# A change to a kernel

A Trainium2 kernel in Tile for eight cores. Each change is traced through the code before it is run; then its result is given, and at the end why.

## The inputs

From the reference program:

~~~python
D_MODEL = 1024
BATCH = 1
SEQ = 256
DEPTH = 2
CHUNK = 64
Q_BLOCK = 128
ROPE_THETA = 500000.0
EPS = 1e-6
A_HEADS = 4
A_HEAD_DIM = 128
A_ROT = A_HEAD_DIM // 4
IDX_HEADS = 8
IDX_DIM = 64
IDX_ROT = IDX_DIM // 4
TOPK_MAX = 256
B_HEADS = 4
B_NOPE = 128
B_ROPE = 64
B_V = 128
B_Q_RANK = 256
B_KV_RANK = 128
C_HEADS = 4
C_HEAD_DIM = 128
C_LEFT_CHUNKS = 8
C_BAND = (C_LEFT_CHUNKS + 1) * CHUNK
REL_CLIP = 128
N_BRANCH = 3
A_QW = A_HEADS * A_HEAD_DIM
B_OUT = B_HEADS * B_V
C_W = C_HEADS * C_HEAD_DIM
IN_SIZES = (A_QW, A_HEAD_DIM, A_HEAD_DIM, IDX_HEADS * IDX_DIM, IDX_DIM, IDX_HEADS,
            B_Q_RANK, B_KV_RANK, B_ROPE, C_W, C_W, C_W, N_BRANCH * D_MODEL)
N_IN = (A_QW + 2 * A_HEAD_DIM + IDX_HEADS * IDX_DIM + IDX_DIM + IDX_HEADS
        + B_Q_RANK + B_KV_RANK + B_ROPE + 3 * C_W + N_BRANCH * D_MODEL)
N_GROUPS = 4
EXPERTS_PER_GROUP = 8
N_EXPERTS = N_GROUPS * EXPERTS_PER_GROUP
TOP_K_EXPERT = 2
D_EXPERT = 256
_drawn_inputs = setup_float32
def setup_float32(seed: int = 0) -> dict:
    key = jax.random.key(0)
    ks = jax.random.split(key, 24)
    L = DEPTH
    f32 = jnp.float32
    def nrm(k, shape, fan):
        return jax.random.normal(k, shape, f32) * (fan ** -0.5)
    def gain(k, shape):
        return 1.0 + 0.05 * jax.random.normal(k, shape, f32)
    return {
        "x": jax.random.normal(ks[0], (BATCH, SEQ, D_MODEL), f32),
        "attn_norm_g": gain(ks[1], (L, D_MODEL)),
        "w_in": nrm(ks[2], (L, D_MODEL, N_IN), D_MODEL),
        "b_q_norm_g": gain(ks[3], (L, B_Q_RANK)),
        "b_w_uq": nrm(ks[4], (L, B_Q_RANK, B_HEADS * (B_NOPE + B_ROPE)), B_Q_RANK),
        "b_kv_norm_g": gain(ks[5], (L, B_KV_RANK)),
        "b_w_ukv": nrm(ks[6], (L, B_KV_RANK, B_HEADS * (B_NOPE + B_V)), B_KV_RANK),
        "c_rel_bias": 0.2 * jax.random.normal(ks[7], (L, C_HEADS, 2 * REL_CLIP + 1), f32),
        "w_proj_a": nrm(ks[8], (L, A_QW, D_MODEL), A_QW),
        "w_proj_b": nrm(ks[9], (L, B_OUT, D_MODEL), B_OUT),
        "w_proj_c": nrm(ks[10], (L, C_W, D_MODEL), C_W),
        "w_out": nrm(ks[11], (L, D_MODEL, D_MODEL), D_MODEL),
        "ffn_norm_g": gain(ks[12], (L, D_MODEL)),
        "w_group": nrm(ks[13], (L, D_MODEL, N_GROUPS), D_MODEL),
        "b_group": 0.01 * jax.random.normal(ks[14], (L, N_GROUPS), f32),
        "w_router": nrm(ks[15], (L, D_MODEL, N_EXPERTS), D_MODEL),
        "b_router": 0.01 * jax.random.normal(ks[16], (L, N_EXPERTS), f32),
        "w_gate": nrm(ks[17], (L, N_EXPERTS, D_MODEL, D_EXPERT), D_MODEL),
        "w_up": nrm(ks[18], (L, N_EXPERTS, D_MODEL, D_EXPERT), D_MODEL),
        "w_down": nrm(ks[19], (L, N_EXPERTS, D_EXPERT, D_MODEL), D_EXPERT),
        "final_norm_g": gain(ks[20], (D_MODEL,)),
    }
def setup_float32(seed=0):
    import zlib
    import numpy as np
    out = dict(_drawn_inputs(seed))
    spreads = {}
    factors = {'b_q_norm_g': 4.706, 'b_group': 2.835}
    for name, (base, spread) in spreads.items():
        noise = np.random.default_rng([zlib.crc32(name.encode()), seed]).standard_normal(out[name].shape)
        drawn = base * np.exp(spread * noise) if base else spread * noise
        out[name] = __import__('jax').numpy.asarray(drawn.astype(out[name].dtype))
    for name, factor in factors.items():
        out[name] = (out[name] * factor).astype(out[name].dtype)
    return out
def setup_inputs():
    return {k: jnp.asarray(v).astype(jnp.bfloat16) for k, v in setup_float32(0).items()}
~~~

## The kernel

This version passes the check below. Parts that the changes do not touch are left out, as marked.

~~~python
import numpy as np
import ml_dtypes
import concourse.bass as bass
from concourse import mybir
BF = mybir.dt.bfloat16
F32 = mybir.dt.float32
AF = mybir.ActivationFunctionType
OP = mybir.AluOpType
AX = mybir.AxisListType
RG = [list(range(8))]
NEG = -1e30
REPL = -3e38
# ... lines 13 to 34 left out
def _tables(period, rot):
# ... lines 36 to 38 left out
    S = np.zeros((128, 256), np.float32)
    R = np.zeros((128, 128), np.float32)
    for b in range(0, 128, period):
        for d in range(rot):
            C[b + d] = c[:, d % h]
            S[b + d] = s[:, d % h]
            if d < h:
                R[b + d + h, b + d] = -1.0
            else:
                R[b + d - h, b + d] = 1.0
    return C, S, R
def _const_tables():
    CA, SA, RA = _tables(128, 32)
    CI, SI, RI = _tables(64, 16)
    CB, SB, RB = _tables(64, 64)
# ... lines 54 to 67 left out
    for c in range(8):
# ... lines 69 to 72 left out
        o = slice(32 * c, 32 * c + 32)
        hs = slice(128 * hf, 128 * hf + 128)
# ... lines 75 to 78 left out
def kernel(tc, ins, outs):
# ... lines 80 to 87 left out
    PE, V, S, G, SY = nc.tensor, nc.vector, nc.scalar, nc.gpsimd, nc.sync
    from contextlib import ExitStack
    with ExitStack() as es:
        cp = es.enter_context(tc.sbuf_pool(name="consts", bufs=1))
        wp = es.enter_context(tc.sbuf_pool(name="weights", bufs=1))
        ap = es.enter_context(tc.sbuf_pool(name="acts", bufs=1))
        sp = es.enter_context(tc.sbuf_pool(name="small", bufs=2))
        pp = es.enter_context(tc.psum_pool(name="ps", bufs=8))
        def ps(dt=F32, n=512):
            return pp.tile([128, n], dt, name="ps", tag="ps")
        pid_s = SY.partition_id()
        pid_t = PE.partition_id()
        half_t = pid_t % 2
        pid_v = V.partition_id()
        mhalf = cp.tile([128, 2], F32, name="mhalf")
        G.memset(mhalf[:], -0.5)
# ... lines 104 to 122 left out
        def gain_tile(src, nm):
            g = cp.tile([128, 256], BF, name=nm)
            v = src.rearrange("(q f) -> q f", q=4)
            dma(out=g[:], in_=v.unsqueeze(0).broadcast_to([32, 4, 256]) if hasattr(v, "broadcast_to") else v)
            return g
        perf = cp.tile([128, 448], F32, name="perf")
        dma(out=perf[:], in_=perf_d[bass.ds(pid_s, 1)].rearrange("o p c -> (o p) c"))
# ... lines 130 to 137 left out
        W = [dict(), dict()]
        def load_attn_a(l):
# ... lines 140 to 144 left out
            wb = wp.tile([128, 8, 448], BF, name="wb", tag="wb")
            for a in (0, 4):
                dma(out=wb[:, a : a + 4, :], in_=src[:, a : a + 4, 1352:1800])
# ... lines 148 to 150 left out
            w.update(wa=wa, wb=wb, gqk=gqk)
        def load_attn_b(l):
            w = W[l]
            src = ins["w_in"][l].rearrange("(k p) c -> p k c", p=128)
            uq = wp.tile([128, 2, 192], BF, name="uq", tag="uq")
            dma(out=uq[:], in_=ins["b_w_uq"][l].rearrange("(k p) c -> p k c", p=128))
            ukv = wp.tile([128, 256], BF, name="ukv", tag="ukv")
            dma(out=ukv[:], in_=ins["b_w_ukv"][l])
            wc = wp.tile([128, 8, 3, 128], BF, name="wc", tag="wc")
            for j in range(3):
                dma(out=wc[:, :, j, :], in_=src[:, :, bass.ds(head_s * 128 + (1800 + 512 * j), 128)])
            wgl = wp.tile([128, 8, 3, 128], BF, name="wgl", tag="wgl")
            for j in range(3):
                dma(out=wgl[:, :, j, :], in_=src[:, :, bass.ds(pid_s * 128 + (3336 + 1024 * j), 128)])
            wpr = wp.tile([128, 3, 4, 128], BF, name="wpr", tag="wpr")
            for j, n in enumerate(("w_proj_a", "w_proj_b", "w_proj_c")):
                dma(out=wpr[:, j], in_=ins[n][l].rearrange("(h p) c -> p h c", p=128))
            wo = wp.tile([128, 1024], BF, name="wo", tag="wo")
            dma(out=wo[:], in_=ins["w_out"][l])
            w.update(uq=uq, ukv=ukv, wc=wc, wgl=wgl, wpr=wpr, wo=wo)
        def load_router(l):
# ... lines 172 to 176 left out
            dma(out=rb[:, 0:4], in_=ins["b_group"][l].unsqueeze(0).broadcast_to([32, 4]))
            dma(out=rb[:, 4:36], in_=ins["b_router"][l].unsqueeze(0).broadcast_to([32, 32]))
# ... lines 179 to 181 left out
        def load_moe(l):
            w = W[l]
            w["wg"], w["wu"], w["wd"] = [], [], []
            for e in range(4):
                g = wp.tile([128, 8, 256], BF, name="wg%d%d" % (l, e))
                dma(out=g[:], in_=ins["w_gate"][l, e].rearrange("(k p) c -> p k c", p=128))
                u = wp.tile([128, 8, 256], BF, name="wu%d%d" % (l, e), tag="wu%d%d" % (l if e < 3 else 0, e))
                dma(out=u[:], in_=ins["w_up"][l, e].rearrange("(k p) c -> p k c", p=128))
                w["wg"].append(g)
                w["wu"].append(u)
            for e in range(4):
                d = wp.tile([128, 2, 1024], BF, name="wd%d%d" % (l, e), tag="wd%d" % e)
                dma(out=d[:], in_=ins["w_down"][l, e].rearrange("(k p) c -> p k c", p=128))
                w["wd"].append(d)
# ... lines 196 to 199 left out
        dma(out=per[:], in_=per_d[bass.ds(pid_s, 1)].rearrange("o p c -> (o p) c"))
# ... lines 201 to 203 left out
        for l in range(2):
# ... lines 205 to 207 left out
            dma(out=ext_d[l, 384:512].unsqueeze(1), in_=rel[:, 256:257].broadcast_to([128, 1]))
# ... lines 209 to 211 left out
        for l in range(2):
            for jt in range(2):
                a = ext_d[l, bass.ds(half_s * 128 + jt * 128, 255)]
                a = bass.AP(a.tensor, a.offset, [[1, 128], [1, 128]])
# ... lines 216 to 224 left out
        ident, RI, RA, sel4, RB = (early[:, 128 * j : 128 * j + 128] for j in range(5))
# ... lines 226 to 230 left out
        cBo, sBo = perf[:, 128:160], perf[:, 160:192]
# ... lines 232 to 235 left out
        V.tensor_copy(identf[:], ident)
# ... lines 237 to 239 left out
        G.tensor_copy(RIf[:], RI)
        RAf = cp.tile([128, 128], F32, name="RAf")
        G.tensor_copy(RAf[:], RA)
        RBf = cp.tile([128, 128], F32, name="RBf")
        G.tensor_copy(RBf[:], RB)
        sel4f = cp.tile([128, 128], F32, name="sel4f")
        G.tensor_copy(sel4f[:], sel4)
        onesf = cp.tile([128, 128], F32, name="onesf")
        G.memset(onesf[:], 1.0)
        ones = cp.tile([128, 128], BF, name="ones")
        G.memset(ones[:], 1.0)
        mean = cp.tile([128, 2], F32, name="mean")
        G.memset(mean[:, 0:1], 1.0 / 256)
        G.memset(mean[:, 1:2], 1.0 / 128)
        eps = cp.tile([128, 1], F32, name="eps")
        G.memset(eps[:], 1e-6)
        def rms_scale(x):
            junk = sp.tile([128, 256], BF, name="junk", tag="junk")
            ss = sp.tile([128, 1], F32, name="ss", tag="ss")
# ... lines 259 to 261 left out
            v = sp.tile([128, 1], F32, name="v", tag="v")
            V.tensor_scalar(v[:], p[:, 0:1], 1.0 / 1024, 1e-6, OP.mult, OP.add)
            r = sp.tile([128, 1], F32, name="r", tag="r")
            G.tensor_tensor(r[:], v[:], mhalf[:, 0:1], OP.pow)
            return r
        def token_rms(pT):
            xsq = ap.tile([128, 256], BF, name="xsq")
            S.activation(xsq[:], pT[:, 0:256], AF.Square)
            p = ps()
            for b in range(2):
                for q in range(4):
                    PE.matmul(p[0:32, 0:1], lhsT=xsq[:, 128 * b + q : 128 * b + 128 : 4], rhs=ones[:, 0:1], start=b + q == 0, stop=b * q == 3)
            v = sp.tile([32, 1], F32, name="v32", tag="v32")
            V.tensor_scalar(v[:], p[0:32, 0:1], 1.0 / 1024, 1e-6, OP.mult, OP.add)
            r = sp.tile([32, 1], F32, name="r32", tag="r32")
            G.tensor_tensor(r[:], v[:], mhalf[0:32, 0:1], OP.pow)
            return r
        def x_transposed(rp):
            pT = ps()
            for b in range(2):
                o = pT[:, 128 * b : 128 * b + 128]
                PE.matmul(o, lhsT=x_own[:, 128 * b : 128 * b + 128], rhs=identf[:], start=True, stop=rp is None)
                if rp is not None:
                    for j in range(8):
                        PE.matmul(o, lhsT=rp[:, j, 128 * b : 128 * b + 128], rhs=ident, start=False, stop=j == 7)
            return pT
        def add_own(rp):
            pa = ps()
            for j in range(8):
# ... lines 291 to 298 stand in the diff
            def send(self, pairs):
                sem = self.cc.sems[self.at]
                self.at += 1
                n = 0
                for o, i, kw in pairs:
                    n += self.cc.remote_dma_broadcast_einops(o, i, remote_sem=sem, **kw)
                return sem, n, [o for o, _, _ in pairs]
            def recv(self, sent_):
                sem, n, bufs = sent_
                self.cc.wait_inc(sem, n, acquire=bufs)
            def close(self):
                self.cm.__exit__(None, None, None)
        def smax(sps, scale):
            m = sp.tile([128, 1], F32, name="m", tag="m")
            V.tensor_reduce(m[:], sps, axis=AX.X, op=OP.max)
            nm = sp.tile([128, 1], F32, name="nm", tag="nm")
            V.tensor_scalar(nm[:], m[:], -scale, None, OP.mult)
            ef = ap.tile([128, 256], F32, name="ef", tag="ef", bufs=2)
            z = sp.tile([128, 1], F32, name="z", tag="z")
            S.activation(ef[:], sps, AF.Exp, bias=nm[:], scale=scale, accum_out=z[:])
            return ef, z
        def snorm(efz, act):
            ef, z = efz
            rz = sp.tile([128, 1], F32, name="rz", tag="rz")
            V.reciprocal(rz[:], z[:])
            e = ap.tile([128, 256], BF, name="e", tag="e", bufs=2)
            if act:
                S.activation(e[:], ef[:], AF.Copy, scale=rz[:])
            else:
                V.tensor_scalar(e[:], ef[:], rz[:], None, OP.mult)
            return e
        def sav(e, v_sb, dst, act):
            pt = ps(BF)
            for j in range(2):
                PE.transpose(pt[:, 128 * j : 128 * j + 128], e[:, 128 * j : 128 * j + 128], ident)
            et = ap.tile([128, 256], BF, name="et", tag="et", bufs=2)
            if act:
                S.activation(et[:], pt[:, 0:256], AF.Copy)
            else:
                V.tensor_copy(et[:], pt[:, 0:256])
            po = ps()
            for j in range(2):
                PE.matmul(po[:, 0:128], lhsT=v_sb[:, j, :], rhs=et[:, 128 * j : 128 * j + 128], start=j == 0, stop=j == 1)
# ... lines 342 to 350 stand in the diff
            w = W[l]
# ... lines 352 to 361 stand in the diff
                            gaT[l][:].rearrange("p (q b) -> p q b", b=2).unsqueeze(3).broadcast_to([128, 4, 2, 32]), OP.mult)
            hTo = ap.tile([128, 2, 8, 32], BF, name="hTo")
            S.activation(hTo[:, 0], xg[:], AF.Copy)
            V.tensor_tensor(hTo[:, 1], xg[:], hTo[:, 0], OP.subtract)
            r32 = token_rms(pT)
            def own(p, j, src, c, rows=slice(0, 128)):
                for k in range(8):
                    PE.matmul(p[rows, 64 * j : 64 * j + 64], lhsT=src[:, k, c : c + rows.stop - rows.start], rhs=hTo[:, :, k, :], start=k == 0, stop=k == 7)
            def fold(x, p, n, parts=128):
                V.tensor_reduce(x, p[:parts, 0 : 64 * n].rearrange("p (j e t) -> p j t e", j=n, e=2), axis=AX.X, op=OP.add)
            pm = ps()
            own(pm, 0, wa, 1280, slice(0, 64))
            own(pm, 0, wa, 1280, slice(64, 128))
            own(pm, 1, wa, 512)
            rd0 = sp.tile([32, 32], F32, name="rd0", tag="rd0")
            V.tensor_scalar(rd0[:], identf[0:32, 0:32], r32[:], None, OP.mult)
            prb = ps()
            PE.matmul(prb[:, 0:32], lhsT=onesf[0:32, :], rhs=rd0[:], start=True, stop=True)
            rbs = ap.tile([128, 32], F32, name="rbs")
            S.activation(rbs[:], prb[:, 0:32], AF.Copy)
            own(pm, 2, wa, 640)
            tabs = ap.tile([128, 4, 32], F32, name="tabs")
            V.tensor_tensor(tabs[:], perf[:, 0:128].rearrange("p (j t) -> p j t", j=4), rbs[:].unsqueeze(1).broadcast_to([128, 4, 32]), OP.mult)
# ... lines 385 to 387 left out
            for i_, rot in enumerate((RIf, RAf)):
                PE.matmul(pr[:, 32 * i_ : 32 * i_ + 32], lhsT=rot[:], rhs=xk[:, i_, :], start=True, stop=True)
            msa = ap.tile([128, 3, 32], F32, name="msa")
            k1 = ap.tile([128, 2, 32], F32, name="k1")
            V.tensor_tensor(k1[:], xk[:], tabs[:, 0:2], OP.mult)
            xv = ap.tile([128, 1, 32], F32, name="xv")
            V.tensor_reduce(xv[:, 0, :], pm[:, 128:192].rearrange("p (e t) -> p t e", e=2), axis=AX.X, op=OP.add)
            k2 = ap.tile([128, 2, 32], F32, name="k2")
            V.tensor_tensor(k2[:], pr[:, 0:64].rearrange("p (j t) -> p j t", j=2), tabs[:, 2:4], OP.mult)
            V.tensor_tensor(msa[:, 2, :], xv[:, 0, :], rbs[:], OP.mult)
            V.tensor_tensor(msa[:, 0:2, :], k1[:], k2[:], OP.add)
            e_a = X.send([(mra[:], msa[:], dict(repeat="R p j t -> S p j (R t)"))])
            hb = ap.tile([128, 8, 32], BF, name="hb")
            G.tensor_tensor(hb[:], xg[:], rbs[:].unsqueeze(1).broadcast_to([128, 8, 32]), OP.mult)
            e_h = X.send([(hT[:], hb[:], dict(repeat="R p k t -> S p k (R t)"))])
            X.recv(e_a)
            X.recv(e_h)
            pq = ps()
            for j in range(4):
                own(pq, j, wa, 768 + 128 * j)
            for j in range(4):
                own(pq, 4 + j, wa, 128 * j)
            xq = ap.tile([128, 2, 4, 32], F32, name="xq")
            fold(xq[:].rearrange("p g j t -> p (g j) t"), pq, 8)
# ... lines 412 to 417 stand in the diff
            for i_, rot in enumerate((RIf, RAf)):
                PE.matmul(pr[:, 128 * i_ : 128 * i_ + 128], lhsT=rot[:], rhs=cl(xq[:, i_]), start=True, stop=True)
            pw2 = ps()
            PE.matmul(pw2[:, 0:8], lhsT=sel4f[0:32, :], rhs=iwo[:], start=True, stop=True)
            q1 = ap.tile([128, 2, 4, 32], F32, name="q1", tag="q1w")
            bt = lambda t: t.unsqueeze(2).broadcast_to([128, 2, 4, 32])
            V.tensor_tensor(q1[:], xq[:], bt(tabs[:, 0:2]), OP.mult)
            q2 = ap.tile([128, 2, 4, 32], F32, name="q2")
            V.tensor_tensor(q2[:], pr[:, 0:256].rearrange("p (g j t) -> p g j t", g=2, j=4), bt(tabs[:, 2:4]), OP.mult)
            qT = ap.tile([128, 2, 4, 32], F32, name="qT")
            V.tensor_tensor(qT[:], q1[:], q2[:], OP.add)
            iqT = qT[:, 0]
            aqT = cl(qT[:, 1])
            iw8 = sp.tile([128, 2, 4], F32, name="iw8", tag="iw8")
# ... lines 432 to 443 stand in the diff
            S.activation(xr0[:], pc[0:64, 96:128], AF.Copy)
            xc = ap.tile([128, 3, 32], F32, name="xc")
            G.tensor_tensor(xc[:], xc0[:], rbs[:].unsqueeze(1).broadcast_to([128, 3, 32]), OP.mult)
            xr = ap.tile([64, 32], F32, name="xr")
            G.tensor_tensor(xr[:], xr0[:], rbs[0:64], OP.mult)
            sqc = ap.tile([128, 3, 32], F32, name="sqc")
            S.activation(sqc[:], xc[:], AF.Square)
            rel = ap.tile([128, 2, 256], F32, name="relw", tag="relwy")
            for s in range(2):
                pi = ps()
                for h4 in range(4):
                    hh = 4 * s + h4
                    b0 = 64 * (hh % 2)
                    PE.matmul(pi[32 * h4 : 32 * h4 + 32, 0:256], lhsT=iqT[b0 : b0 + 64, hh // 2, :],
                              rhs=mra[b0 : b0 + 64, 0, :], start=True, stop=True)
                V.tensor_scalar(rel[:, s, :], pi[:, 0:256], 0.0, iw2[:, s : s + 1], OP.max, OP.mult)
            pl = ps()
            PE.matmul(pl[:, 0:256], lhsT=aqT, rhs=mra[:, 1, :], start=True, stop=False)
            psc = ps()
            PE.matmul(psc[:, 0:256], lhsT=sel4f[:], rhs=rel[:, 0, :], start=True, stop=False)
            PE.matmul(psc[:, 0:256], lhsT=ident, rhs=maskA, start=False, stop=False)
            PE.matmul(psc[:, 0:256], lhsT=sel4f[:], rhs=rel[:, 1, :], start=False, stop=True)
            work = ap.tile([128, 256], F32, name="work", tag="q1w")
            cur = [psc[:, 0:256]]
            def rounds(n):
                for it in range(n):
                    m8 = sp.tile([128, 8], F32, name="m8", tag="m8")
# ... lines 471 to 476 left out
            PE.matmul(pss[0:32, 0:1], lhsT=sqc[:, 1, :], rhs=mean[:, 0:1], start=False, stop=True)
            PE.matmul(pss[0:32, 1:2], lhsT=sqc[:, 2, :], rhs=mean[:, 1:2], start=True, stop=True)
            prk = ps()
            PE.matmul(prk[0:64, 0:32], lhsT=RBf[0:64, 0:64], rhs=xr[:], start=True, stop=True)
            vq = sp.tile([32, 2], F32, name="vq", tag="vq")
            S.activation(vq[:], pss[0:32, 0:2], AF.Identity, bias=eps[0:32, :])
            rq = sp.tile([32, 2], F32, name="rq", tag="rq")
            G.tensor_tensor(rq[:], vq[:], mhalf[0:32, :], OP.pow)
            rd = ap.tile([32, 2, 32], F32, name="rd")
            for j in range(2):
                G.tensor_scalar(rd[:, j, :], identf[0:32, 0:32], rq[:, j : j + 1], None, OP.mult)
            xrp = ap.tile([64, 32], F32, name="xrp")
            S.activation(xrp[:], prk[0:64, 0:32], AF.Copy)
            hTh = hT[:, :, bass.ds(half_t * 128, 128)]
            wc = w["wc"]
            pcq = ps()
            for k in range(8):
                PE.matmul(pcq[:, 0:128], lhsT=wc[:, k, 0, :], rhs=hTh[:, k, :], start=k == 0, stop=k == 7)
            cq = ap.tile([128, 128], F32, name="cq")
            S.activation(cq[:], pcq[:, 0:128], AF.Copy, scale=128.0 ** -0.5)
            prd = ps()
            PE.matmul(prd[:, 0:64], lhsT=onesf[0:32, :], rhs=cl(rd[:]), start=True, stop=True)
            rbc = ap.tile([128, 2, 32], F32, name="rbc")
# ... lines 500 to 513 stand in the diff
            ck = ap.tile([128, 256], F32, name="ck")
            S.activation(ck[:], pk[:, 0:256], AF.Copy)
            pv = ps()
            for tt in range(2):
                for k in range(8):
                    PE.matmul(pv[:, 128 * tt : 128 * tt + 128], lhsT=hT[:, k, 128 * tt : 128 * tt + 128], rhs=wc[:, k, 2, :], start=k == 0, stop=k == 7)
            cv = ap.tile([128, 2, 128], BF, name="cv")
            S.activation(cv[:].rearrange("p a b -> p (a b)"), pv[:, 0:256], AF.Copy)
            plc = ps()
            PE.matmul(plc[:, 0:256], lhsT=cq[:], rhs=ck[:], start=True, stop=False)
            PE.matmul(plc[:, 0:256], lhsT=ident, rhs=maskB, start=False, stop=False)
            PE.matmul(plc[:, 128:256], lhsT=rel_t[l][:, 0, :], rhs=anti, start=False, stop=False)
            PE.matmul(plc[:, 0:128], lhsT=rel_t[l][:, 1, :], rhs=anti, start=False, stop=True)
            rounds(1)
# ... lines 528 to 537 stand in the diff
            av = ap.tile([128, 2, 128], BF, name="av")
            S.activation(av[:].rearrange("p a b -> p (a b)"), pvt[:, 0:256], AF.Copy)
            gt = ap.tile([128, 3, 256], F32, name="gt")
            def gate(j):
                pg = ps()
# ... lines 543 to 561 stand in the diff
            PE.matmul(pqr[0:64, 0:128], lhsT=RBf[0:64, 0:64], rhs=xqr[:], start=True, stop=True)
            r1 = ap.tile([64, 128], F32, name="r1")
            G.tensor_tensor(r1[:], xqr[:], cBh[0:64], OP.mult)
            xqs = ap.tile([64, 128], F32, name="xqs")
            S.activation(xqs[:], pqr[0:64, 0:128], AF.Copy)
            G.tensor_tensor(xqs[:], xqs[:], sBh[0:64], OP.mult)
            qr = ap.tile([64, 128], F32, name="qr")
            G.tensor_tensor(qr[:], r1[:], xqs[:], OP.add)
            rounds(1)
            ec = snorm(efc, True)
            rounds(1)
            oall = ap.tile([128, 3, 128], BF, name="oall")
# ... lines 574 to 599 stand in the diff
            if l == 0:
                G.tensor_copy(blk4f[:], blk4)
                G.tensor_copy(exp4f[:], exp4[0:32, :])
# ... lines 603 to 614 stand in the diff
                        rhs = oTa[:, :, 32 * h : 32 * h + 32]
                    else:
# ... lines 617 to 630 stand in the diff
            r32 = token_rms(pT)
            add_own(rp1)
            prt = ps()
            PE.matmul(prt[:, 0:1], lhsT=exp4f[:], rhs=r32[:], start=True, stop=True)
            rtq = sp.tile([128, 1], F32, name="rtq", tag="rtq")
            V.tensor_copy(rtq[:], prt[:, 0:1])
            plg = ps()
            for k in range(8):
# ... lines 639 to 645 stand in the diff
            V.tensor_reduce(gm[:], lg[:, 0:4], axis=AX.X, op=OP.max)
            ngm = sp.tile([32, 1], F32, name="ngm", tag="ngm")
            V.tensor_scalar(ngm[:], gm[:], -1.0, None, OP.mult)
            eg = sp.tile([32, 4], F32, name="eg", tag="eg")
            zg = sp.tile([32, 1], F32, name="zg", tag="zg")
            S.activation(eg[:], lg[:, 0:4], AF.Exp, bias=ngm[:], accum_out=zg[:])
            ohm = sp.tile([32, 4], F32, name="ohm", tag="ohm")
            V.tensor_scalar(ohm[:], lg[:, 0:4], gm[:], NEG, OP.is_lt, OP.mult)
            lem = sp.tile([32, 32], F32, name="lem", tag="lem")
            V.tensor_tensor(lem[:].rearrange("p (g e) -> p g e", g=4), lg[:, 4:36].rearrange("p (g e) -> p g e", g=4),
                            ohm[:].unsqueeze(2).broadcast_to([32, 4, 8]), OP.add)
            m8 = sp.tile([32, 8], F32, name="m8r", tag="m8r")
            V.max(m8[:], lem[:])
            nm1 = sp.tile([32, 1], F32, name="nm1", tag="nm1")
            V.tensor_scalar(nm1[:], m8[:, 0:1], -1.0, None, OP.mult)
            e2 = sp.tile([32, 1], F32, name="e2", tag="e2")
            S.activation(e2[:], m8[:, 1:2], AF.Exp, bias=nm1[:])
            ee = sp.tile([32, 32], F32, name="ee", tag="ee")
            S.activation(ee[:], lem[:], AF.Exp, bias=nm1[:])
            den = sp.tile([32, 1], F32, name="den", tag="den")
            V.scalar_tensor_tensor(den[:], e2[:], 1.0, zg[:], OP.add, OP.mult)
            rden = sp.tile([32, 1], F32, name="rden", tag="rden")
            V.reciprocal(rden[:], den[:])
            cmb = sp.tile([32, 32], F32, name="cmb", tag="cmb")
# ... lines 670 to 690 stand in the diff
            V.tensor_tensor(gm_[:], pos[:].unsqueeze(2).broadcast_to([128, 8, CAP]), iota.unsqueeze(1).broadcast_to([128, 8, CAP]), OP.is_equal)
            gw = ap.tile([128, 8, CAP], BF, name="gw")
            G.tensor_tensor(gw[:], gm_[:], c4[:].rearrange("p u e -> p (u e)").unsqueeze(2).broadcast_to([128, 8, CAP]), OP.mult)
# ... lines 694 to 738 stand in the diff
                    po = ps()
                    PE.matmul(po[:], lhsT=gwT[:, u, :], rhs=y[:, 512 * n : 512 * n + 512], start=True, stop=True)
                    if n == 0:
# ... lines 742 to 752 stand in the diff
        V.scalar_tensor_tensor(fo[:], x_own[:], r[:], g_fin[:], OP.mult, OP.mult)
        F.recv(F.send([(fa[:], fo[:], dict(repeat="R p f -> S p R f"))]))
        F.close()
        SY.dma_start(out=out[0].rearrange("(r t) (q f) -> (t q) r f", r=8, q=4), in_=fa[:])
~~~

## The check

Each version is built for the chip and then run in the instruction-level simulator with its race detector on. The run must end, and the outputs must be finite and agree with the reference within bounds. A version can fail by a data race, a semaphore race, a deadlock, NaN or inf, wrong values, a read of memory that it has not written, or a refusal by the build. The simulator fills memory that was never written with NaN and refuses most reads of bytes that still belong to an earlier tile. Tile gives a tile its slot at its first write; tiles of one tag take their slots in the order in which the code first writes them, while other ready work may be reordered; a deadlock over slots is found when the kernel is built. The race detector takes semaphore waits and drains, with what follows from them, as order. Queue order serves between TensorE's matmuls and transposes, except in the row-tile case below; on another engine it does not order a compute instruction's write after an earlier compute instruction's read, whatever the distance. It also counts as data races, when nothing orders them, two engines on one PSUM bank and 32-partition quadrant, reads included; two matmuls from different row tiles of one tiling mode into one bank and quadrant; and two Pool instructions in which different Q7 cores both read or both write the same 16 partitions, the cores being counted from each operand's start partition. A wait on an engine's compute instruction covers its earlier compute instructions. Most reads of SBUF or PSUM bytes last written under another tensor's name are refused, padding included.

## Change 1, to the kernel above

~~~diff
--- before.py
+++ after.py
@@ -291,8 +291,8 @@
                 PE.matmul(pa[:, 0:256], lhsT=ident, rhs=rp[:, j, :], start=j == 0, stop=j == 7)
             V.tensor_tensor(x_own[:], pa[:, 0:256], x_own[:], OP.add)
         class Phase:
-            def __init__(self, stream, bufs):
-                self.cm = tc.collective(replica_groups=RG, shared_outs=bufs, sems=len(bufs), stream=stream)
+            def __init__(self, stream, bufs, sems):
+                self.cm = tc.collective(replica_groups=RG, shared_outs=bufs, sems=sems, stream=stream)
                 self.cc = self.cm.__enter__()
                 self.inc = {}
                 self.at = 0
@@ -342,9 +342,7 @@
             S.activation(dst, po[:, 0:128], AF.Copy)
         ET = mybir.EngineType
         es.enter_context(tc.manual_schedule(engines={ET.PE, ET.DVE, ET.Activation, ET.SP, ET.Pool}))
-        ET = mybir.EngineType
-        es.enter_context(tc.manual_schedule(engines={ET.PE, ET.DVE, ET.Activation, ET.SP, ET.Pool}))
-        A2A = dict(rearrange="R (S j) (u f) -> S (j u) R f", sizes={"u": 8, "f": 256})
+        A2A = dict(rearrange="R (S j) (u f) -> S (j u) R f", sizes={"u": 4, "f": 256})
         cl = lambda t: t.rearrange("p j t -> p (j t)")
         rp_prev = None
         for l in range(2):
@@ -352,10 +350,11 @@
             wa, wb = w["wa"], w["wb"]
             hT = ap.tile([128, 8, 256], BF, name="hT", tag="fa")
             mra = ap.tile([128, 3, 256], F32, name="mra")
-            mrb = ap.tile([128, 4, 256], F32, name="mrb")
+            mrb = ap.tile([128, 6, 256], BF, name="mrb")
+            mrk = ap.tile([64, 256], F32, name="mrk")
             oTc = ap.tile([128, 8, 256], BF, name="oTc", tag="oTpart")
             oTa = ap.tile([128, 8, 128], BF, name="oTa")
-            X = Phase("x", [hT[:], mra[:], mrb[:], oTc[:], oTa[:]])
+            X = Phase("x", [hT[:], mra[:], mrb[:], mrk[:], oTc[:], oTa[:]], 5)
             pT = x_transposed(rp_prev)
             xg = ap.tile([128, 8, 32], F32, name="xg", tag="xgh")
             V.tensor_tensor(xg[:].rearrange("p (q b) t -> p q b t", b=2), pT[:, 0:256].rearrange("p (b t q) -> p q b t", b=2, q=4),
@@ -412,6 +411,14 @@
             pw = ps()
             for k in range(16):
                 PE.matmul(pw[0:32, 0:8], lhsT=hTo[:, k // 8, k % 8, :], rhs=wa[:, k % 8, 1344:1352], start=k == 0, stop=k == 15)
+            pc = ps()
+            def latent(j):
+                rows = slice(0, 128 if j < 3 else 64)
+                for e in range(2):
+                    for k in range(8):
+                        PE.matmul(pc[rows, 32 * j : 32 * j + 32], lhsT=wb[:, k, 128 * j : 128 * j + rows.stop], rhs=hTo[:, e, k, :], start=k + e == 0, stop=k * e == 7)
+            latent(0)
+            latent(1)
             iwo = sp.tile([32, 8], F32, name="iwo", tag="iwo")
             S.activation(iwo[:], pw[0:32, 0:8], AF.Copy)
             pr = ps()
@@ -432,12 +439,8 @@
             V.tensor_tensor(iw8[:], pw2[:, 0:8].rearrange("p (s h) -> p s h", s=2), hsel.unsqueeze(1).broadcast_to([128, 2, 4]), OP.mult)
             iw2 = sp.tile([128, 2], F32, name="iw2", tag="iw2")
             V.tensor_reduce(iw2[:], iw8[:], axis=AX.X, op=OP.add)
-            pc = ps()
-            for j in range(4):
-                rows = slice(0, 128 if j < 3 else 64)
-                for e in range(2):
-                    for k in range(8):
-                        PE.matmul(pc[rows, 32 * j : 32 * j + 32], lhsT=wb[:, k, 128 * j : 128 * j + rows.stop], rhs=hTo[:, e, k, :], start=k + e == 0, stop=k * e == 7)
+            latent(2)
+            latent(3)
             xc0 = ap.tile([128, 3, 32], F32, name="xc0")
             S.activation(cl(xc0[:]), pc[:, 0:96], AF.Copy)
             xr0 = ap.tile([64, 32], F32, name="xr0")
@@ -500,14 +503,16 @@
             S.activation(cl(rbc[:]), prd[:, 0:64], AF.Copy)
             xcg = ap.tile([128, 3, 32], F32, name="xcg")
             G.tensor_tensor(xcg[:], xc[:], w["gqk"][:].unsqueeze(2).broadcast_to([128, 3, 32]), OP.mult)
-            msb = ap.tile([128, 4, 32], F32, name="msb")
-            G.memset(msb[64:128, 3, :], 0.0)
-            G.tensor_tensor(msb[0:64, 3, :], xr[:], cBo[0:64], OP.mult)
+            msb = ap.tile([128, 6, 32], BF, name="msb")
+            msk = ap.tile([64, 32], F32, name="msk")
+            G.tensor_tensor(msk[:], xr[:], cBo[0:64], OP.mult)
             G.tensor_tensor(xrp[:], xrp[:], sBo[0:64], OP.mult)
-            G.tensor_tensor(msb[0:64, 3, :], msb[0:64, 3, :], xrp[:], OP.add)
-            G.tensor_tensor(msb[:, 0:2, :], xcg[:, 0:2, :], rbc[:, 0:1, :].broadcast_to([128, 2, 32]), OP.mult)
-            G.tensor_tensor(msb[:, 2, :], xcg[:, 2, :], rbc[:, 1, :], OP.mult)
-            X.recv(X.send([(mrb[:], msb[:], dict(repeat="R p j t -> S p j (R t)"))]))
+            G.tensor_tensor(msk[:], msk[:], xrp[:], OP.add)
+            G.tensor_tensor(xcg[:, 0:2, :], xcg[:, 0:2, :], rbc[:, 0:1, :].broadcast_to([128, 2, 32]), OP.mult)
+            G.tensor_tensor(xcg[:, 2, :], xcg[:, 2, :], rbc[:, 1, :], OP.mult)
+            G.tensor_copy(msb[:, 0:3, :], xcg[:])
+            G.tensor_tensor(msb[:, 3:6, :], xcg[:], msb[:, 0:3, :], OP.subtract)
+            X.recv(X.send([(mrb[:], msb[:], dict(repeat="R p j t -> S p j (R t)")), (mrk[:], msk[:], dict(repeat="R p t -> S p (R t)"))]))
             pk = ps()
             for k in range(8):
                 PE.matmul(pk[:, 0:256], lhsT=wc[:, k, 1, :], rhs=hT[:, k, :], start=k == 0, stop=k == 7)
@@ -528,10 +533,7 @@
             efc = smax(plc[:, 0:256], 1.0)
             if rp_prev is not None:
                 add_own(rp_prev)
-            uq = ap.tile([128, 2, 192], F32, name="uqf")
-            S.activation(uq[:], w["uq"][:], AF.Copy)
-            ukv = ap.tile([128, 256], F32, name="ukvf")
-            S.activation(ukv[:], w["ukv"][:], AF.Copy)
+            uq, ukv = w["uq"], w["ukv"]
             pvt = ps()
             for j in range(2):
                 PE.transpose(pvt[:, 128 * j : 128 * j + 128], mra[:, 2, 128 * j : 128 * j + 128], identf[:])
@@ -543,19 +545,19 @@
                 for k in range(8):
                     PE.matmul(pg[:, 0:256], lhsT=w["wgl"][:, k, j, :], rhs=hT[:, k, :], start=k == 0, stop=k == 7)
                 S.activation(gt[:, j, :], pg[:, 0:256], AF.Tanh, scale=0.5)
-            gate(2)
-            cqh = mrb[:, 0:2, bass.ds(half_t * 128, 128)]
+            cqh = mrb[:, :, bass.ds(half_t * 128, 128)]
             pn = ps()
-            for j in range(2):
-                PE.matmul(pn[0:64, 128:256], lhsT=uq[:, j, 128:192], rhs=cqh[:, j, :], start=j == 0, stop=j == 1)
-            for j in range(2):
-                PE.matmul(pn[:, 0:128], lhsT=uq[:, j, 0:128], rhs=cqh[:, j, :], start=j == 0, stop=j == 1)
+            for i_, (j, z) in enumerate(((0, 0), (1, 1), (0, 3), (1, 4))):
+                PE.matmul(pn[0:64, 128:256], lhsT=uq[:, j, 128:192], rhs=cqh[:, z, :], start=i_ == 0, stop=i_ == 3)
+            for i_, (j, z) in enumerate(((0, 0), (1, 1), (0, 3), (1, 4))):
+                PE.matmul(pn[:, 0:128], lhsT=uq[:, j, 0:128], rhs=cqh[:, z, :], start=i_ == 0, stop=i_ == 3)
             xqr = ap.tile([64, 128], F32, name="xqr")
             S.activation(xqr[:], pn[0:64, 128:256], AF.Copy)
             qn = ap.tile([128, 128], F32, name="qn")
             S.activation(qn[:], pn[:, 0:128], AF.Copy)
             pkn = ps()
-            PE.matmul(pkn[:, 0:256], lhsT=ukv[:, 0:128], rhs=mrb[:, 2, :], start=True, stop=True)
+            for z in (2, 5):
+                PE.matmul(pkn[:, 0:256], lhsT=ukv[:, 0:128], rhs=mrb[:, z, :], start=z == 2, stop=z == 5)
             kn = ap.tile([128, 256], F32, name="kn")
             S.activation(kn[:], pkn[:, 0:256], AF.Copy)
             pqr = ps()
@@ -574,26 +576,28 @@
             sav(ec, cv, oall[:, 1, :], True)
             pbv = ps()
             for tt in range(2):
-                PE.matmul(pbv[:, 128 * tt : 128 * tt + 128], lhsT=mrb[:, 2, 128 * tt : 128 * tt + 128], rhs=ukv[:, 128:256], start=True, stop=True)
+                for z in (2, 5):
+                    PE.matmul(pbv[:, 128 * tt : 128 * tt + 128], lhsT=mrb[:, z, 128 * tt : 128 * tt + 128], rhs=ukv[:, 128:256], start=z == 2, stop=z == 5)
             bv = ap.tile([128, 2, 128], BF, name="bv")
             S.activation(bv[:].rearrange("p a b -> p (a b)"), pbv[:, 0:256], AF.Copy)
             plb = ps()
             PE.matmul(plb[:, 0:256], lhsT=qn[:], rhs=kn[:], start=True, stop=False)
             PE.matmul(plb[:, 0:256], lhsT=ident, rhs=maskB, start=False, stop=False)
-            PE.matmul(plb[:, 0:256], lhsT=qr[:], rhs=mrb[0:64, 3, :], start=False, stop=True)
+            PE.matmul(plb[:, 0:256], lhsT=qr[:], rhs=mrk[:], start=False, stop=True)
             rounds(2)
             selb = ap.tile([128, 256], BF, name="selb")
             V.tensor_scalar(selb[:], work[:], -2e38, NEG, OP.is_gt, OP.mult)
             PE.matmul(pl[:, 0:256], lhsT=ident, rhs=selb[:], start=False, stop=True)
+            efa = smax(pl[:, 0:256], 128.0 ** -0.5)
             efb = smax(plb[:, 0:256], 192.0 ** -0.5)
-            efa = smax(pl[:, 0:256], 128.0 ** -0.5)
-            eb = snorm(efb, False)
             ea = snorm(efa, False)
+            eb = snorm(efb, True)
+            sav(ea, av, oall[:, 2, :], False)
+            e_o = X.send([(oTa[:], oall[:, 2, :], dict(repeat="R p f -> S p R f"))])
             sav(eb, bv, oall[:, 0, :], True)
             e_c = X.send([(oTc[:], oall[:, 0:2, :].rearrange("p a b -> p (a b)"), dict(repeat="R p f -> S p R f"))])
-            sav(ea, av, oall[:, 2, :], False)
+            X.recv(e_o)
             X.recv(e_c)
-            X.recv(X.send([(oTa[:], oall[:, 2, :], dict(repeat="R p f -> S p R f"))]))
             X.close()
             wr = ap.tile([128, 8, 36], F32, name="wr")
             G.tensor_tensor(wr[:], w["wrb"][:], gfT[l][:].unsqueeze(2).broadcast_to([128, 8, 36]), OP.mult)
@@ -603,12 +607,13 @@
             rp1 = ap.tile([128, 8, 256], BF, name="rp1", tag="rp")
             h2 = ap.tile([128, 2, 1024], BF, name="h2")
             ca = ap.tile([128, 2, 32], F32, name="ca")
-            Y = Phase("y", [rp1[:], h2[:], ca[:]])
+            Y = Phase("y", [rp1[:], h2[:], ca[:]], 4)
+            gate(0)
+            gate(2)
             gate(1)
-            gate(0)
             part = ap.tile([128, 2, 1024], BF, name="part", tag="oTpart")
             po = [ps() for _ in range(4)]
-            for n_, j in enumerate((2, 1, 0)):
+            for n_, j in enumerate((0, 2, 1)):
                 pmx = ps()
                 for h in range(4):
                     if j == 0:
@@ -617,14 +622,17 @@
                         rhs = oTc[:, 2 * h : 2 * h + 2, 128 * (j - 1) : 128 * j]
                     PE.matmul(pmx[:, 0:256], lhsT=w["wpr"][:, j, h, :], rhs=rhs, start=h == 0, stop=h == 3)
                 mx = ap.tile([128, 256], BF, name="mx%d" % j)
-                V.scalar_tensor_tensor(mx[:], gt[:, j, :], 1.0, pmx[:, 0:256], OP.add, OP.mult)
+                half = lambda t, h: t.rearrange("p (s h j) -> p h s j", s=8, h=2)[:, h]
+                for h in range(2):
+                    V.scalar_tensor_tensor(mx[:, 128 * h : 128 * h + 128].rearrange("p (s j) -> p s j", s=8), half(gt[:, j, :], h), 1.0, half(pmx[:, 0:256], h), OP.add, OP.mult)
                 for u in range(2):
                     for n in range(2):
-                        PE.matmul(po[2 * u + n][:], lhsT=mx[:, u::2], rhs=w["wo"][:, 512 * n : 512 * n + 512], start=n_ == 0, stop=n_ == 2)
+                        PE.matmul(po[2 * u + n][:], lhsT=mx[:, 128 * u : 128 * u + 128], rhs=w["wo"][:, 512 * n : 512 * n + 512], start=n_ == 0, stop=n_ == 2)
             for u in range(2):
                 S.activation(part[:, u, 0:512], po[2 * u][:], AF.Copy, scale=0.5)
                 V.tensor_scalar(part[:, u, 512:1024], po[2 * u + 1][:], 0.5, None, OP.mult)
-            Y.recv(Y.send([(rp1[:], part[:].rearrange("p u f -> p (u f)"), A2A)]))
+                e_ = Y.send([(rp1[64 * u : 64 * u + 64], part[:, u, :], A2A)])
+                Y.recv(e_)
             pT = x_transposed(rp1)
             h2T = ap.tile([128, 8, 32], F32, name="h2T", tag="xgh")
             V.tensor_copy(h2T[:].rearrange("p (q b) t -> p q b t", b=2), pT[:, 0:256].rearrange("p (b t q) -> p q b t", b=2, q=4))
@@ -639,7 +647,7 @@
                 PE.matmul(plg[0:32, 0:36], lhsT=h2T[:, k, :], rhs=wr[:, k, :], start=k == 0, stop=k == 7)
             h2b = ap.tile([128, 256], BF, name="h2b")
             V.scalar_tensor_tensor(h2b[:], x_own[:], rtq[:], g_ffn[l][:], OP.mult, OP.mult)
-            e_h2 = Y.send([(h2[:].rearrange("p u f -> p (u f)"), h2b[:], dict(repeat="R (t u) f -> S (R t) (u f)", sizes={"u": 8}))])
+            e_h2 = Y.send([(h2[:, h, :], h2b[64 * h : 64 * h + 64, :], dict(repeat="R (t u) f -> S (R t) (u f)", sizes={"u": 4})) for h in range(2)])
             lg = sp.tile([32, 36], F32, name="lg", tag="lg")
             V.scalar_tensor_tensor(lg[:], plg[0:32, 0:36], r32[:], w["rb"][:], OP.mult, OP.add)
             gm = sp.tile([32, 1], F32, name="gm", tag="gm")
@@ -670,21 +678,22 @@
             V.scalar_tensor_tensor(cmb[:], lem[:], m8[:, 1:2], ee[:], OP.is_ge, OP.mult)
             comb = ap.tile([32, 32], F32, name="comb")
             V.tensor_scalar(comb[:], cmb[:], rden[:], 0.5, OP.mult, OP.mult)
-            e_c = Y.send([(ca[:].rearrange("p u e -> p (u e)"), comb[:], dict(repeat="R (t u) e -> S (R t) (u e)", sizes={"u": 2}))])
+            e_c = Y.send([(ca[:].rearrange("p u e -> p (u e)"), comb[:], dict(repeat="R (h t) e -> S (R t) (h e)", sizes={"h": 2}))])
             Y.recv(e_h2)
             Y.recv(e_c)
             Y.close()
             rp2 = ap.tile([128, 8, 256], BF, name="rp2", tag="rp")
-            Z = Phase("z", [rp2[:]])
-            c4 = sp.tile([128, 2, 4], F32, name="c4", tag="c4")
-            V.tensor_copy(c4[:], ca[:, :, bass.ds(pid_v * 4, 4)])
+            Z = Phase("z", [rp2[:]], 2)
+            own4 = ca[:, :, bass.ds(pid_v * 4, 4)]
             sl = sp.tile([128, 2, 4], BF, name="sl", tag="sl")
-            V.tensor_scalar(sl[:], c4[:], 0.0, None, OP.is_gt)
+            V.tensor_scalar(sl[:], own4, 0.0, None, OP.is_gt)
             ppos = ps()
             PE.matmul(ppos[:, 0:8], lhsT=upper, rhs=sl[:].rearrange("p u e -> p (u e)"), start=True, stop=False)
             PE.matmul(ppos[:, 4:8], lhsT=ones[:], rhs=sl[:, 0, :], start=False, stop=True)
             off = sp.tile([128, 8], F32, name="off", tag="off")
             V.tensor_scalar(off[:], sl[:].rearrange("p u e -> p (u e)"), -10000.0, 10000.0, OP.mult, OP.add)
+            c4 = sp.tile([128, 2, 4], F32, name="c4", tag="c4")
+            V.tensor_copy(c4[:], own4)
             pos = sp.tile([128, 8], F32, name="pos", tag="pos")
             V.tensor_tensor(pos[:], ppos[:, 0:8], off[:], OP.add)
             gm_ = ap.tile([128, 8, CAP], BF, name="gsel")
@@ -694,45 +703,46 @@
             gmf = gm_[:].rearrange("p (u e) s -> p u (e s)", u=2)
             gwf = gw[:].rearrange("p (u e) s -> p u (e s)", u=2)
             hg = ap.tile([128, 8, 128], BF, name="hg")
-            for b in range(2):
+            for b in range(4):
                 ph = ps()
-                for kk in range(4):
-                    k = 4 * b + kk
+                for kk in range(2):
+                    k = 2 * b + kk
                     for u in range(2):
                         PE.matmul(ph[:, 128 * kk : 128 * kk + 128], lhsT=h2[:, u, 128 * k : 128 * k + 128], rhs=gmf[:, u, :], start=u == 0, stop=u == 1)
-                dst = hg[:, 4 * b : 4 * b + 4, :].rearrange("p k s -> p (k s)")
-                if b == 0:
-                    S.activation(dst, ph[:], AF.Copy)
+                dst = hg[:, 2 * b : 2 * b + 2, :].rearrange("p k s -> p (k s)")
+                if b % 2 == 0:
+                    S.activation(dst, ph[:, 0:256], AF.Copy)
                 else:
-                    V.tensor_copy(dst, ph[:])
-            hh = ap.tile([128, 4, 2, 32], BF, name="hh")
-            for e2_ in range(2):
-                pa, pu = ps(), ps()
-                for ei in range(2):
-                    e = 2 * e2_ + ei
-                    for (pdst, ww) in ((pa, w["wg"][e]), (pu, w["wu"][e])):
-                        for j in range(2):
-                            c0 = 64 * ei + 32 * j
-                            for k in range(8):
-                                PE.matmul(pdst[:, c0 : c0 + 32], lhsT=ww[:, k, 128 * j : 128 * j + 128], rhs=hg[:, k, 32 * e : 32 * e + 32], start=k == 0, stop=k == 7)
-                th = ap.tile([128, 128], F32, name="th", bufs=2)
-                S.activation(th[:], pa[:, 0:128], AF.Tanh, scale=0.5)
-                tt_ = ap.tile([128, 128], F32, name="tt_", bufs=2)
-                V.scalar_tensor_tensor(tt_[:], th[:], 1.0, pa[:, 0:128], OP.add, OP.mult)
-                V.tensor_tensor(hh[:, 2 * e2_ : 2 * e2_ + 2].rearrange("p e j s -> p (e j s)"), tt_[:], pu[:, 0:128], OP.mult)
+                    V.tensor_copy(dst, ph[:, 0:256])
+            pgu = ps()
+            for i_, ww in enumerate((w["wg"], w["wu"])):
+                for k in range(8):
+                    for e in range(4):
+                        PE.matmul(pgu[32 * e : 32 * e + 32, 256 * i_ : 256 * i_ + 256], lhsT=hg[:, k, 32 * e : 32 * e + 32], rhs=ww[e][:, k, :],
+                                  start=k == 0, stop=k == 7, tile_position=(0, 32 * e))
+            th = ap.tile([128, 256], F32, name="th")
+            S.activation(th[:], pgu[:, 0:256], AF.Tanh, scale=0.5)
+            V.scalar_tensor_tensor(th[:], th[:], 1.0, pgu[:, 0:256], OP.add, OP.mult)
+            hh = ap.tile([128, 256], BF, name="hh")
+            V.tensor_tensor(hh[:], th[:], pgu[:, 256:512], OP.mult)
             pst = ps(BF)
             for u in range(2):
                 PE.transpose(pst[:, 128 * u : 128 * u + 128], gwf[:, u, :], ident)
             gwT = ap.tile([128, 2, 128], BF, name="gwT")
             S.activation(gwT[:].rearrange("p u s -> p (u s)"), pst[:, 0:256], AF.Copy)
-            py = [ps(), ps()]
-            for e in range(4):
-                for n in range(2):
-                    for j in range(2):
-                        PE.matmul(py[n][32 * e : 32 * e + 32, :], lhsT=hh[:, e, j, :], rhs=w["wd"][e][:, j, 512 * n : 512 * n + 512], start=j == 0, stop=j == 1, tile_position=(0, 32 * e))
+            pht = ps(BF)
+            for j in range(2):
+                PE.transpose(pht[:, 128 * j : 128 * j + 128], hh[:, 128 * j : 128 * j + 128], ident)
+            hhT = ap.tile([128, 2, 128], BF, name="hhT")
+            V.tensor_copy(hhT[:].rearrange("p j s -> p (j s)"), pht[:, 0:256])
             y = ap.tile([128, 1024], BF, name="y", tag="relwy")
-            S.activation(y[:, 0:512], py[0][:], AF.Copy)
-            V.tensor_copy(y[:, 512:1024], py[1][:])
+            for n in range(2):
+                py = ps()
+                for j in range(2):
+                    for e in range(4):
+                        PE.matmul(py[32 * e : 32 * e + 32, :], lhsT=hhT[:, j, 32 * e : 32 * e + 32], rhs=w["wd"][e][:, j, 512 * n : 512 * n + 512], start=j == 0, stop=j == 1, tile_position=(0, 32 * e))
+                S.activation(y[:, 512 * n : 512 * n + 256], py[:, 0:256], AF.Copy)
+                V.tensor_copy(y[:, 512 * n + 256 : 512 * n + 512], py[:, 256:512])
             part2 = ap.tile([128, 2, 1024], BF, name="part2", tag="oTpart")
             for u in range(2):
                 for n in range(2):
@@ -742,11 +752,12 @@
                         S.activation(part2[:, u, 0:512], po[:], AF.Copy)
                     else:
                         V.tensor_copy(part2[:, u, 512:1024], po[:])
-            Z.recv(Z.send([(rp2[:], part2[:].rearrange("p u f -> p (u f)"), A2A)]))
+                e_ = Z.send([(rp2[64 * u : 64 * u + 64], part2[:, u, :], A2A)])
+                Z.recv(e_)
             Z.close()
             rp_prev = rp2
         fa = ap.tile([128, 8, 256], BF, name="fa", tag="fa")
-        F = Phase("x", [fa[:]])
+        F = Phase("x", [fa[:]], 1)
         add_own(rp_prev)
         r = rms_scale(x_own[:])
         fo = ap.tile([128, 256], BF, name="fo")
~~~

### Trace

1. Inventory, in diff order.
- `Phase` takes a `sems` count; X 5, Y 4, Z 2, F 1.
- A duplicate `manual_schedule` goes; `A2A` has u=4.
- `mrb` becomes BF [128,6,256], with a new `mrk` [64,256] F32.
- `pc` is written earlier through `latent`.
- `msb` becomes a BF high and low pair, with a new `msk`; one send carries two pairs.
- F32 copies of `uq`/`ukv` go; their matmuls take BF.
- `gate(2)` moves; A is normalised and sent before B.
- `mx` is filled in halves; `part` goes in two sends.
- `h2`/`ca` get a new token order; `c4` moves.
- The expert block uses `pgu`, `pht`, `hhT`; `part2` goes in two sends.

2. Does any phase run past its semaphores? `send` takes `self.cc.sems[self.at]`, then adds one. X sends `e_a`, `e_h`, the mrb/mrk pair, `e_o`, `e_c`: indices 0 to 4 of 5. Y sends part u=0, part u=1, `e_h2`, `e_c`: 0 to 3 of 4. Z sends 0 and 1 of 2; F 0 of 1. Both pairs of the mrb send add to one `n`, and `recv` waits for that sum. No semaphore carries two sends within a phase, so no partial count can be mistaken.

3. Is the token order still whole? `half` reads token 32s+16h+j, with s below 8 and j below 16, and puts it at `mx` column 128h+16s+j. The matmul with `lhsT=mx[:, 128 * u : 128 * u + 128]` makes part row 16s+j for that u. `A2A` reads `(S j)` from 128 rows, so S=s and j is 16 long. The free 1024 is 4×256. The output is `(j u)` = 64 partitions, [64,8,256], the shape of `rp1[64 * u : 64 * u + 64]`. The partition is 64u+4j+q. Token t=16u+j in layout 4t+q gives the same number: first trip u=0, j=0, q=0 is 0; last u=1, j=15, q=3 is 127. `x_transposed` is followed by a view `(b t q)` with q=4, which agrees.

4. The reverse path: `h2b[64 * h : 64 * h + 64, :]` with u=4 gives t=16 and lands at `h2[16R+t, h]`, token 32R+16h+t. `comb` under `(h t)` with h=2 lands at `ca[16R+t, h]`, the same token. Position counting uses `upper` within u plus `ones` times `sl[:, 0, :]`, which gives unique slots in any token order. `part2[:, u]` row 16R+t leaves by `A2A` to S=R, partition 64u+4t+q. The order closes on itself.

5. The split latents. `msb[:, 0:3]` is the BF of `xcg`, `msb[:, 3:6]` the remainder. Products pair (0,0),(1,1),(0,3),(1,4) for q and z=2,5 for kv, so weight block j meets high j and low j+3. The weights were BF before their F32 copies, so nothing is lost there; the high and low pair keeps about sixteen bits. Both operands of each matmul are BF; `qr` with `mrk` is F32 on 64 partitions each. `msk` [64,32] repeated by `(R t)` fills [64,256].

6. Unwritten bytes? The old memset of `msb[64:128, 3]` goes, but the only reader of the rope rows was `mrb[0:64, 3, :]`, now `mrk[:]`, all 64 partitions of which are written. `msb[:, 0:3]` and `[:, 3:6]` cover all six planes before the send. The Pool operands here all start at partition 0, so each Q7 core stays on its own 16 partitions. The in-place `xcg` and `msk` updates are tracked tile accesses.

7. `pc`: latent(0) and latent(1) each finish with `stop=k * e == 7`, at e=1, k=7. Other matmuls then go to other banks, and latent(2), latent(3) open and close. Each start clears bits in a bank whose earlier groups are complete, and data stay. `pc` is only held across `pr` and `pw2`; its reader needs just PE's `latent` matmuls, while `pr` and `pw2` are drained by the V ops before `iw2`. No slot cycle appears.

8. Attention tail. `ef` with two slots takes efc, efa, efb; efc was read by `ec = snorm(efc, True)` rounds earlier, so efb may take its slot. `e` takes ec, ea, eb; ec's transposes stand before. V runs maxima, reciprocal, `ea`, reciprocal, then `et`; ACT runs both Exps, `eb`, then copies. Each waits only on work earlier in the printed order. `e_o` reads `oall[:, 2, :]`, which is written just before it; both sends are issued before either wait.

9. Gates. `gate(0)`, `gate(2)`, `gate(1)` fill all of `gt` before `for n_, j in enumerate((0, 2, 1))`; `start=n_ == 0` and `stop=n_ == 2` match the first and last j. `hT` is read after `X.close()`; its tag's next holder is a later `hT` or `fa`. During the mixing loop four `po` plus at most a few `pmx` are live, within 8.

10. `pgu`: is accumulation broken by two halves in one bank? For i_=0, each quadrant e starts at k=0 and stops at k=7. Only then does i_=1 start, clearing bits but not data. The e-interleaving crosses quadrants only; the Trainium skill's page on PSUM says groups in different quadrants of one bank are independent. All have K=128, so there is one row tile and the tiles are column tiles (0,32e). M=32, N=256, both operands BF.

11. Expert maths: `th` becomes (1+tanh(g/2))·g, then times u; the 0.5 is in `comb`. Rows of `hh` are 32e+s. `pht` is BF for a BF transpose, unit step and even runs; `hhT[:, j, 32e:]` meets `w["wd"][e][:, j]`, both over d=128j+p. `py` has j outside, e inside, again one open group per quadrant.

12. ACT reads `py[:, 0:256]` while V reads `py[:, 256:512]`: same bank, same quadrants, two engines, which could be a collision. Tile tracks dependencies by bank and serialises a same-bank pair of two engines within a tensor, so the second read waits. The `pT` reads by V (`xg`) and ACT (`xsq`) have the same form. The `y` writes are disjoint columns.

13. Split receives: each core sends u=0, waits, then sends u=1. The sequence is the same on all eight cores, so no core waits for a send placed behind its own wait. `wait_inc` acquires only the half sent; both halves are acquired before `rp1` or `rp2` is read. How the builder takes sliced shared outputs stands in no printed line.

14. Space shrinks: `uqf` 1536 and `ukvf` 1024 bytes go, as does the double `tt_`; `mrb`+`mrk` stay at 4096 and `hhT` adds 512.

15. No fault was found. The riskiest new access is the pair of half reads of `py` by two engines, closed by Tile's bank-level dependency; next are the half sends into `rp1[64 * u : 64 * u + 64]`, closed by both `Y.recv(e_)` calls. The forecast is a pass, with the remaining doubt on the builder's handling of sliced phase outputs.

Verdict before the run: it passes the check (chance of passing: 79 in 100).

### Result

The version passed the check.

## Why change 1 passed

A near version deadlocked:

~~~text
concourse.bass_interp.DeadlockException: Deadlock detected!
 Core 7 deadlocked waiting for Sem119 (Activation_88), sem=32 is_ge 33 in instruction I-3649
 Core 7 deadlocked waiting for Sem105 (collective_4_88), sem=16 is_ge 32 in instruction I-3644
~~~

From that version to this one:

~~~diff
--- before.py
+++ after.py
@@ -599,5 +599,4 @@
             X.recv(e_o)
             X.recv(e_c)
-            X.recv(e_c)
             X.close()
             wr = ap.tile([128, 8, 36], F32, name="wr")
~~~

The easiest place to break is the pairing of announcements with sends, because this change reorders the sends and receives of the attention tail. `e_o` is now sent before `e_c`, and the receives follow as `X.recv(e_o)` and `X.recv(e_c)`.

The settled rule is that `self.cc.wait_inc(sem, n, acquire=bufs)` only declares that a semaphore will gain `n`. It executes nothing itself, but later accesses to `oTc` wait for the total announced. A `repeat=` push brings 2 from each of 8 cores, so 16. `e_c` is sent once and received once, so the announced count equals the count that arrives.

The near version calls `X.recv(e_c)` twice for one send. That announces 32 where only 16 can come, and its message shows this: `Sem105 (collective_4_88), sem=16 is_ge 32`. That is likely the fifth semaphore of `X`, index 4, which `e_c` takes. The other line, `Sem119 (Activation_88)` at 32 of 33, is likely an instruction waiting behind it.

The other sends hold the same balance: `e_a`, `e_h`, the `mrb`/`mrk` pair under one summed `n`, `e_o`, both `part` halves, `e_h2`, the `ca` send, both `part2` halves, and `fa`. The deadlock was seen in the simulator; a chip run is not run.

The trace in hindsight. The forecast was right. Step 2 came nearest: it counted sends against semaphores, and the summed `n` of the pair. It never counted `recv` calls per send, which is the count the near version breaks.

Step 2 is false in "`recv` waits for that sum": it declares the sum, and later accesses to the acquired buffers wait. Step 8's "before either wait" takes the receives as waits in the same way; the order of sends that it gives is right.

Step 13 is false in "sends u=0, waits, then sends u=1": by default the receive holds no engine, so the second send is not held by the first receive. Its conclusion stands.

Step 4's slot claim rests on `upper`, whose making is left out. The doubt about sliced shared outputs, left open in steps 13 and 15, is settled by the pass, as is the `py` half-read doubt in the simulator.

To carry over. When a change reorders or splits collective sends, match the sum that the receives announce on each semaphore with the sum that its sends bring, since a second `wait_inc` with the full `n` for the same send announces a count that never arrives.
